# A change to a kernel

A Trainium2 kernel in Tile for eight cores. Each change is traced through the code before it is run; then its result is given, and at the end why.

## The inputs

From the reference program:

~~~python
D_MODEL = 2048
BATCH = 1
SEQ = 256
DEPTH = 1
MIX_WIDTH = D_MODEL
FOURIER_WIDTH = MIX_WIDTH // 2
N_FOURIER_GROUPS = 4
FOURIER_GROUP_DIM = FOURIER_WIDTH // N_FOURIER_GROUPS
ATTN_WIDTH = MIX_WIDTH - FOURIER_WIDTH
HEAD_DIM = 128
N_HEADS = ATTN_WIDTH // HEAD_DIM
WINDOW_DILATIONS = ((128, 1), (512, 4), (2048, 16))
D_FF = 4 * D_MODEL
IN_WIDTH = FOURIER_WIDTH + 3 * ATTN_WIDTH
RMS_EPS = 1e-6
kernel_name = "hybrid_fourier_dilated_alibi_block"
_drawn_inputs = setup_float32
def setup_float32(seed: int = 0) -> dict:
    key = jax.random.key(0)
    ks = jax.random.split(key, 10)
    f32 = jnp.float32
    x = jax.random.normal(ks[0], (BATCH, SEQ, D_MODEL), f32)
    norm_mix_g = 1.0 + 0.02 * jax.random.normal(ks[1], (DEPTH, D_MODEL), f32)
    w_in = jax.random.normal(ks[2], (DEPTH, D_MODEL, IN_WIDTH), f32) * D_MODEL ** -0.5
    w_fourier = jax.random.normal(ks[3], (DEPTH, N_FOURIER_GROUPS, FOURIER_GROUP_DIM, FOURIER_GROUP_DIM), f32) * FOURIER_GROUP_DIM ** -0.5
    w_out = jax.random.normal(ks[4], (DEPTH, MIX_WIDTH, D_MODEL), f32) * MIX_WIDTH ** -0.5
    norm_mlp_g = 1.0 + 0.02 * jax.random.normal(ks[5], (DEPTH, D_MODEL), f32)
    w_up = jax.random.normal(ks[6], (DEPTH, D_MODEL, D_FF), f32) * D_MODEL ** -0.5
    w_down = jax.random.normal(ks[7], (DEPTH, D_FF, D_MODEL), f32) * D_FF ** -0.5
    norm_final_g = 1.0 + 0.02 * jax.random.normal(ks[8], (D_MODEL,), f32)
    return {"x": x, "norm_mix_g": norm_mix_g, "w_in": w_in, "w_fourier": w_fourier,
            "w_out": w_out, "norm_mlp_g": norm_mlp_g, "w_up": w_up, "w_down": w_down,
            "norm_final_g": norm_final_g}
def setup_float32(seed=0):
    import zlib
    import numpy as np
    out = dict(_drawn_inputs(seed))
    spreads = {}
    factors = {'norm_mix_g': 4.899, 'norm_mlp_g': 3.251, 'norm_final_g': 2.863}
    for name, (base, spread) in spreads.items():
        noise = np.random.default_rng([zlib.crc32(name.encode()), seed]).standard_normal(out[name].shape)
        drawn = base * np.exp(spread * noise) if base else spread * noise
        out[name] = __import__('jax').numpy.asarray(drawn.astype(out[name].dtype))
    for name, factor in factors.items():
        out[name] = (out[name] * factor).astype(out[name].dtype)
    return out
def setup_inputs():
    return {k: jnp.asarray(v).astype(jnp.bfloat16) for k, v in setup_float32(0).items()}
~~~

## The kernel

This version passes the check below.

~~~python
import math
from contextlib import ExitStack
import ml_dtypes
import numpy as np
import concourse.bass as bass
from concourse import mybir
from concourse.kernels.custom_comms.mesh import tile_mesh_reducescatter_device
from concourse.libnrt import logical_to_physical_core_id, PhysicalAddress
from concourse.replica_groups import get_dma_mask_from_physical
F32 = mybir.dt.float32
BF16 = mybir.dt.bfloat16
ALU = mybir.AluOpType
ACTF = mybir.ActivationFunctionType
AX = mybir.AxisListType
ENG = mybir.EngineType
EPS = 1e-6
SEQ = 256
ACT_SET = 6
GROUPS = [list(range(8))]
def input_shard_spec():
    c8 = ("core_a", "core_b", "hbm")
    cols = ("hbm", "core_a", "core_b")
    return {
        "x": (None, None, "hbm"),
        "norm_mix_g": (None, "hbm"),
        "w_in": (None, "hbm", None),
        "w_fourier": (None, ("core_a", "core_b"), None, "hbm"),
        "w_out": (None, None, cols),
        "norm_mlp_g": (None, cols),
        "w_up": (None, None, c8),
        "w_down": (None, c8, None),
    }
def _tables():
    s = np.arange(SEQ)
    ang = 2.0 * np.pi * ((s[:, None] * s[None, :]) % SEQ) / SEQ
    cs = np.stack([np.cos(ang) / 16.0, np.sin(ang) / 16.0], axis=1)
    cs = cs[:128]
    dist = np.abs(s[:, None] - s[None, :])
    count = (dist <= 64).astype(np.float64) + (dist % 4 == 0) + (dist % 16 == 0)
    bias = np.empty((8, 128, 2, SEQ))
    for h in range(8):
        b = np.where(count > 0, (2.0 ** -(h + 1)) * dist, 1e30)
        bias[h] = b.reshape(2, 128, SEQ).transpose(1, 0, 2)
    count = count.reshape(2, 128, SEQ).transpose(1, 0, 2)
    bf = ml_dtypes.bfloat16
    return (
        np.ascontiguousarray(cs).astype(bf),
        np.ascontiguousarray(bias).astype(bf),
        np.ascontiguousarray(count).astype(np.uint8),
    )
def kernel(tc, ins, outs):
    nc = tc.nc
    with (
        tc.sbuf_pool(name="sb", bufs=1) as sb,
        tc.psum_pool(name="ps", bufs=1) as ps,
    ):
        _body(tc, nc, ins, outs[0], sb, ps)
def _body(tc, nc, ins, out, sb, ps):
    pe, act, dve, pool, sp = nc.tensor, nc.scalar, nc.vector, nc.gpsimd, nc.sync
    def T(shape, name, dtype=BF16):
        return sb.tile(shape, dtype, name=name)
    def P(bank, shape, dtype=F32):
        return ps.tile(shape, dtype, name=f"p{bank}", tag=f"bank{bank}")
    def after(dma, *insts):
        for i in insts:
            tc.add_manual_dep(
                dma.ins,
                i.ins.name,
                mybir.DependencyInfo(mybir.DependencyClass.Sync, mybir.DependencyReason.DATA),
                reason="load pacing",
            )
        return dma
    cs_d, bias_d, cnt_d = (
        nc.inline_tensor(t, name=n) for t, n in zip(_tables(), ("cs_tab", "bias_tab", "cnt_tab"))
    )
    x = T([128, 2, 1024], "x")
    xT = T([128, 8, SEQ], "xT")
    grow = T([32, 128], "grow")
    gT = T([128, 10], "gT", F32)
    ident = T([128, 128], "ident")
    ident32 = T([128, 128], "ident32", F32)
    ones = T([128, 128], "ones")
    ones32 = T([128, 128], "ones32", F32)
    wq, wk, wu_, wv = (T([128, 8, 256], n) for n in ("wq", "wk", "wu_", "wv"))
    bias = T([128, 2, SEQ], "bias")
    cnt = T([128, 2, SEQ], "cnt", mybir.dt.uint8)
    cs = T([128, 2, 2, SEQ], "cs")
    wf = T([128, 2, 128], "wf")
    wo = T([128, 16, 256], "wo")
    wup = T([128, 2, 4, 2, 1024], "wup")
    wdn = T([128, 4, 8, 512], "wdn")
    g3 = T([64, 512], "g3")
    ssp = T([128, 4], "ssp", F32)
    ssall = T([128, 8, 4], "ssall", F32)
    r_q = T([128, SEQ], "r_q", F32)
    r_k = T([128, SEQ], "r_k", F32)
    r_u = T([128, 2, SEQ], "r_u")
    r_v = T([128, 2, 128], "r_v")
    yf_all = T([128, 8, SEQ], "yf_all")
    ya_all = T([128, 8, SEQ], "ya_all")
    hg_all = [T([128, 8, SEQ], f"hg_all{i}") for i in range(2)]
    ss2_all = T([128, 8, 2], "ss2_all", F32)
    hsel = T([128, 2, 2048], "hsel")
    rs = [T([128, 512], f"rs{c}") for c in range(4)]
    dn0 = T([128, 2048], "dn0")
    f0 = T([64, 512], "f0")
    FIN = ((0, 256), (256, 512))
    fin = [[T([64, 8, b - a], f"fin{t}{a}") for a, b in FIN] for t in range(2)]
    shared1 = [ssall, r_q, r_k, r_u, r_v, yf_all, ya_all, *hg_all, ss2_all]
    shared2 = [*rs, *fin[0], *fin[1]]
    NAMES1 = ["ss", "q", "k", "u", "v", "yf0", "yf1", "ya0", "ya1", "h00", "h01", "h1", "ss2"]
    NAMES2 = ["rs0", "rs1", "rs2", "rs30", "rs31", "rs32", "f0", "f10", "f11", "f12", "f13"]
    S = {}
    def exchanges(names, shared):
        S.clear()
        S.update((n, i) for i, n in enumerate(names))
        return tc.collective(
            replica_groups=GROUPS, shared_outs=[t[:] for t in shared], sems=len(names)
        )
    with tc.manual_schedule(), ExitStack() as stack:
        cc = stack.enter_context(exchanges(NAMES1, shared1))
        def gather(name, dst, src, wait=True):
            inc = cc.remote_dma_broadcast_einops(
                dst, src, remote_sem=cc.sems[S[name]], repeat="R p f -> S p R f"
            )
            if wait:
                cc.wait_inc(cc.sems[S[name]], inc, acquire=[dst])
            return inc
        def a2a(name, dst, src, pattern):
            return cc.remote_dma_broadcast_einops(
                dst, src, remote_sem=cc.sems[S[name]], rearrange=pattern
            )
        chain = []
        def ld(out_, in_, *gates, depth=0):
            i = sp.dma_start(out=out_, in_=in_)
            g = list(gates)
            if depth and len(chain) >= depth:
                g.append(chain[-depth])
            after(i, *g)
            chain.append(i)
            return i
        act.add_instruction(
            mybir.InstLoadActFuncSet(act_func_set_id=ACT_SET, name=nc.get_next_instruction_name())
        )
        xv = ins["x"][0].rearrange("(t p) (h d) -> h p t d", p=128, h=2)
        sp.dma_start(out=x[:, :, 0:512], in_=xv[0])
        act.dma_start(out=x[:, :, 512:1024], in_=xv[1])
        act.dma_start(out=grow[0:8, :], in_=ins["norm_mix_g"].rearrange("o (k p) -> (o k) p", p=128))
        pid_s = sp.partition_id()
        pair_s = sp.snap(pid_s // 2)
        wi = ins["w_in"][0].rearrange("(k p) c -> p k c", p=128)
        wov = ins["w_out"][0].rearrange("(k p) c -> p k c", p=128)
        wupv = ins["w_up"][0].rearrange("(h q c p) f -> p c q h f", h=2, q=4, c=2, p=128)
        wdv = ins["w_down"][0].rearrange("(k p) (c n) -> p c k n", p=128, c=4)
        def load_w(tile, base, *gates, k=slice(0, 8), **kw):
            return ld(tile[:, k, :], wi[:, k, bass.ds(pair_s * 256 + base, 256)], *gates, **kw)
        def load_wo(q, *gates, **kw):
            ld(wo[:, q * 4:q * 4 + 4, :], wov[:, q * 4:q * 4 + 4, :], *gates, **kw)
        def load_up(c, q, h, *gates, **kw):
            ld(wup[:, c, q, h, :], wupv[:, c, q, h, :], *gates, **kw)
        KH = (slice(0, 4), slice(4, 8))
        for kh in KH:
            load_w(wq, 1024, k=kh)
        g3r = T([4, 512], "g3r")
        grow2 = T([2, 128], "grow2")
        sp.dma_start(out=grow2[:], in_=ins["norm_mlp_g"].rearrange("o (k p) -> (o k) p", p=128))
        sp.dma_start(out=g3r[:], in_=ins["norm_final_g"].rearrange("(c f) -> c f", c=4))
        warm = T([128, 512], "warm")
        dve.memset(warm[:], 0.0)
        def fill(bank, n, cols=512):
            p = P(bank, [128, 512])
            for _ in range(n):
                pe.matmul(p[:, 0:cols], lhsT=warm[:, 0:128], rhs=warm[:, 0:cols], start=True, stop=True)
        fill(7, 5)
        pool.memset(ones32[:], 1.0)
        epst = T([128, 1], "epst", F32)
        dve.memset(epst[:], EPS)
        dve.memset(ones[:], 1.0)
        pid_v = dve.partition_id()
        par_v = dve.snap(pid_v % 2)
        oth_v = dve.snap((pid_v + 1) % 2)
        quart_v = dve.snap(pid_v // 2)
        pool.affine_select(
            out=ident32[:], in_=ones32[:], pattern=[[-1, 128]], compare_op=ALU.is_equal,
            fill=0.0, base=0, channel_multiplier=1,
        )
        dve.tensor_copy(ident[:], ident32[:])
        sel = T([128, 68], "sel")
        dve.memset(sel[:], 0.0)
        e16 = T([128, 16], "e16", F32)
        dve.tensor_reduce(e16[:], ident32[:].rearrange("p (r a) -> p a r", a=16), AX.X, ALU.add)
        dve.tensor_copy(sel[:].rearrange("p (a c) -> p a c", c=4)[:, 0:16, 3], e16[:])
        b16 = T([64, 16], "b16", F32)
        dve.tensor_reduce(b16[:], ident32[0:64, 0:64].rearrange("p (a c) -> p a c", c=4), AX.X, ALU.add)
        e4 = T([4, 16, 4], "e4")
        dve.tensor_copy(e4[:], ident[0:4, 0:4].rearrange("p (o c) -> p o c", o=1).to_broadcast([4, 16, 4]))
        gsum = T([64, 16, 4], "gsum", F32)
        dve.tensor_copy(gsum[:], b16[:].rearrange("p (a o) -> p a o", o=1).to_broadcast([64, 16, 4]))
        def inv_sqrt(dst, ssum):
            n = dst.shape[0]
            act.activation(dst[:], ssum[:], ACTF.Ln, scale=1.0 / 2048.0, bias=epst[0:n, :])
            act.activation(dst[:], dst[:], ACTF.Exp, scale=-0.5)
        scr = T([128, 1024], "scr")
        scr2 = T([128, 1024], "scr2")
        def sq_act(t, h):
            act.activation(
                scr[:, 0:512], x[:, t, h * 512:(h + 1) * 512], ACTF.Square,
                accum_out=ssp[:, 2 * h + t:2 * h + t + 1],
            )
        gps = P(6, [128, 16], BF16)
        xps = [P(0, [128, 4, SEQ], BF16), P(1, [128, 2, SEQ], BF16), P(2, [128, 2, SEQ], BF16)]
        xps_k = [xps[0][:, k, :] for k in range(4)] + [xps[1 + k // 2][:, k % 2, :] for k in range(4)]
        def xtrans(k):
            for t in range(2):
                pe.transpose(
                    xps_k[k][:, t * 128:(t + 1) * 128], x[:, t, k * 128:(k + 1) * 128], ident[:]
                )
        def xt_dve(k):
            return dve.tensor_scalar(xT[:, k, :], xps_k[k], gT[:, k:k + 1], None, ALU.mult)
        for k in range(4):
            xtrans(k)
        g_tr = pe.transpose(gps[:, 0:8], grow[0:8, :], ident[0:8, 0:8])
        for k in range(4, 8):
            xtrans(k)
        def sq_dve(t, h):
            return dve.scalar_tensor_tensor(
                scr2[:, 0:512], x[:, t, h * 512:(h + 1) * 512], 1.0, x[:, t, h * 512:(h + 1) * 512],
                ALU.mult, ALU.mult, accum_out=ssp[:, 2 * h + t:2 * h + t + 1],
            )
        for h in range(2):
            sq_act(0, h)
            sq_ev = sq_dve(1, h)
        gather("ss", ssall[:], ssp[:])
        dve.tensor_copy(gT[:, 0:8], gps[:, 0:8])
        for k in range(4):
            xt_dve(k)
        for k in range(4, 8):
            act.activation(xT[:, k, :], xps_k[k], ACTF.Copy, scale=gT[:, k:k + 1])
        load_w(wk, 2048, g_tr, k=KH[0])
        load_w(wk, 2048, k=KH[1])
        for kh in KH:
            load_w(wu_, 0, k=kh, depth=4)
        ld(wf[:], ins["w_fourier"][0, 0].rearrange("(k p) e -> p k e", p=128), depth=4)
        ld(cs[:, 0], cs_d[:], depth=4)
        ld(bias[:], bias_d[bass.ds(pid_s, 1)].rearrange("o p t k -> (o p) t k"), depth=4)
        sst = T([128, 4], "sst", F32)
        dve.tensor_tensor(sst[:], ssall[:, 0, :], ssall[:, 1, :], ALU.add)
        dve.tensor_tensor(sst[:, 0:2], sst[:, 0:2], sst[:, 2:4], ALU.add)
        inv = T([128, 2], "inv", F32)
        inv_sqrt(inv, sst[:, 0:2])
        dinv = T([128, 2, 128], "dinv", F32)
        dve.tensor_scalar(dinv[:, 0, :], ident32[:], inv[:, 0:1], None, ALU.mult)
        act.activation(dinv[:, 1, :], ident32[:], ACTF.Copy, scale=inv[:, 1:2])
        xres = T([128, 2, 256], "xres")
        dve.tensor_copy(xres[:], x[:, :, bass.ds(quart_v * 256, 256)])
        KO = (0, 1, 2, 3, 4, 5, 6, 7)
        def proj_j(p, w, j, ks=KO):
            for k in ks:
                i = pe.matmul(
                    p[:, j, :], lhsT=w[:, k, j * 128:(j + 1) * 128], rhs=xT[:, k, :],
                    start=(k == 0), stop=(k == 7),
                )
            return i
        def send(*items):
            for arm in tc.SwitchCoreId([ENG.Pool], n=128):
                base = arm.logical - arm.logical % 8
                rank = arm.logical % 8
                peer = logical_to_physical_core_id(base + (rank ^ 1))
                pa = PhysicalAddress.from_phys(peer)
                mask = get_dma_mask_from_physical(arm.pa.phys, peer)
                for name, dst, src in items:
                    cc.remote_dma(
                        dst[:], src(1 - rank % 2), remote_sem=cc.sems[S[name]],
                        pid=pa.pnc, routing_id=pa.rid, dma_engine_mask=mask,
                    )
            for name, dst, _ in items:
                cc.wait_inc(cc.sems[S[name]], 16, acquire=[dst[:]])
        q_ps = P(3, [128, 2, SEQ])
        for k in (0, 4, 1, 2, 5, 3, 6, 7):
            for j in range(2):
                pe.matmul(
                    q_ps[:, j, :], lhsT=wq[:, k, j * 128:(j + 1) * 128], rhs=xT[:, k, :],
                    start=(k == 0 and j == 0), stop=(k == 7 and j == 1),
                )
        for sgn in range(2):
            act.activation(
                cs[:, 1].rearrange("p n (k a) -> p n k a", a=2)[:, :, :, sgn],
                cs[:, 0].rearrange("p n (k a) -> p n k a", a=2)[:, :, :, sgn],
                ACTF.Copy, scale=1.0 - 2.0 * sgn,
            )
        k_ps = P(2, [128, 2, SEQ])
        proj_j(k_ps, wk, 0, KO[:4])
        ips = P(6, [128, SEQ])
        pe.matmul(
            ips[:], lhsT=ones32[:], rhs=dinv[:].rearrange("p t c -> p (t c)"), start=True, stop=True
        )
        invb = T([128, 1, SEQ], "invb", F32)
        dve.tensor_copy(invb[:, 0, :], ips[:])
        q_own, q_snd, k_own, k_snd = (T([128, 1, SEQ], n, F32) for n in ("q_own", "q_snd", "k_own", "k_snd"))
        qs = -(128.0 ** -0.5)
        dve.scalar_tensor_tensor(q_snd[:], q_ps[:, bass.ds(oth_v, 1), :], qs, invb[:], ALU.mult, ALU.mult)
        dve.scalar_tensor_tensor(q_own[:], q_ps[:, bass.ds(par_v, 1), :], qs, invb[:], ALU.mult, ALU.mult)
        proj_j(k_ps, wk, 0, KO[4:])
        k_mm = proj_j(k_ps, wk, 1)
        load_w(wv, 3072, k=slice(0, 2), depth=4)
        load_w(wv, 3072, k_mm, k=slice(2, 4))
        k_ev = dve.tensor_tensor(k_snd[:], k_ps[:, bass.ds(oth_v, 1), :], invb[:], ALU.mult)
        dve.tensor_tensor(k_own[:], k_ps[:, bass.ds(par_v, 1), :], invb[:], ALU.mult)
        load_w(wv, 3072, k=KH[1])
        ld(cnt[:], cnt_d[:])
        load_wo(0)
        u_ps = P(4, [128, 2, SEQ])
        um = T([128, 2, SEQ], "um")
        for j in range(2):
            proj_j(u_ps, wu_, j)
        um_ev = act.activation(um[:], u_ps[:], ACTF.Copy)
        load_wo(1, um_ev)
        load_wo(2)
        load_wo(3)
        send(("q", r_q, lambda o: q_snd[:, 0, :]), ("k", r_k, lambda o: k_snd[:, 0, :]))
        qT = T([128, SEQ], "qT", F32)
        kT = T([128, SEQ], "kT", F32)
        dve.tensor_tensor(qT[:], q_own[:, 0, :], r_q[:], ALU.add)
        dve.tensor_tensor(kT[:], k_own[:, 0, :], r_k[:], ALU.add)
        s_ps = [P(t, [128, SEQ]) for t in range(2)]
        def soft_exp(t):
            act.activation(p_[:, t, :], s_sb[:, t, :], ACTF.Exp, scale=-1.0, bias=nm[:, t:t + 1])
        nm = T([128, 2], "nm", F32)
        den = T([128, 2], "den", F32)
        s_sb = T([128, 2, SEQ], "s_sb", F32)
        p_ = T([128, 2, SEQ], "p_")
        pm = T([128, 2, SEQ], "pm")
        pn = T([128, 2, SEQ], "pn")
        for t in range(2):
            pe.matmul(s_ps[t][:], lhsT=qT[:, t * 128:(t + 1) * 128], rhs=kT[:], start=True, stop=True)
            dve.tensor_tensor_reduce(
                s_sb[:, t, :], s_ps[t][:], bias[:, t, :], 1.0, 3.0e38, ALU.add, ALU.min, nm[:, t:t + 1]
            )
            if t == 0:
                soft_exp(t)
        send(("u", r_u, lambda o: um[:]))
        uT = T([128, 2, SEQ], "uT")
        uT_ev = dve.tensor_tensor(uT[:], um[:], r_u[:], ALU.add)
        ab_ps = P(5, [128, 2, 256])
        for m in range(2):
            for n in range(2):
                for k in range(2):
                    pe.matmul(
                        ab_ps[:, m, n * 128:(n + 1) * 128], lhsT=cs[:, k, n, m * 128:(m + 1) * 128],
                        rhs=wf[:, k, :], start=(k == 0), stop=(k == 1),
                    )
        ab = T([128, 2, 256], "ab")
        act.activation(ab[:, :, 0:128], ab_ps[:, :, 0:128], ACTF.Copy)
        act.activation(ab[:, :, 128:256], ab_ps[:, :, 128:256], ACTF.Copy, scale=-1.0)
        soft_exp(1)
        for t in range(2):
            dve.scalar_tensor_tensor(
                pm[:, t, :], p_[:, t, :], 1.0, cnt[:, t, :], ALU.mult, ALU.mult,
                accum_out=den[:, t:t + 1],
            )
            dve.reciprocal(den[:, t:t + 1], den[:, t:t + 1])
            dve.tensor_scalar(pn[:, t, :], pm[:, t, :], den[:, t:t + 1], None, ALU.mult)
        v_snd = T([128, 2, 128], "v_snd")
        v = T([128, 2, 128], "v")
        v_ps = [P(7, [128, 256]), P(3, [128, 256])]
        def values(t):
            for k in range(8):
                pe.matmul(
                    v_ps[t][:], lhsT=xT[:, k, t * 128:(t + 1) * 128], rhs=wv[:, k, :],
                    start=(k == 0), stop=(k == 7),
                )
            return dve.tensor_scalar(
                v_snd[:, t, :], v_ps[t][:, bass.ds(oth_v * 128, 128)], inv[:, t:t + 1], None, ALU.mult
            )
        load_up(0, 0, 0, uT_ev)
        values(0)
        pq_ps = P(2, [128, 2, 256])
        pq = T([128, 2, 256], "pq")
        for t in range(2):
            for m in range(2):
                pe.matmul(
                    pq_ps[:, t, :], lhsT=uT[:, m, t * 128:(t + 1) * 128], rhs=ab[:, m, :],
                    start=(m == 0), stop=(m == 1),
                )
        for t in range(2):
            act.activation(pq[:, t, :], pq_ps[:, t, :], ACTF.Copy, scale=inv[:, t:t + 1])
        values(1)
        send(("v", r_v, lambda o: v_snd[:]))
        TOK = (slice(0, 128), slice(128, 256))
        yf_ps = P(0, [128, SEQ])
        for t in range(2):
            for n in range(2):
                i = pe.matmul(
                    yf_ps[:], lhsT=pq[:, t, n * 128:(n + 1) * 128], rhs=cs[:, t, n, :],
                    start=(t == 0 and n == 0), stop=(t == 1 and n == 1),
                )
                yf_mm = i if t + n == 0 else yf_mm
        ld(wup[:, 0, 0, 1, 0:512], wupv[:, 0, 0, 1, 0:512], yf_mm)
        yf = T([128, SEQ], "yf")
        act.activation(yf[:], yf_ps[:], ACTF.Copy)
        for t in range(2):
            gather(f"yf{t}", yf_all[:, :, TOK[t]], yf[:, TOK[t]])
        pt_ps = [P(1, [128, 2, 128], BF16), P(2, [128, 2, 128], BF16)]
        o_ps = [P(0, [128, 128]), P(2, [128, 128])]
        pT = [T([128, 2, 128], f"pT{t}") for t in range(2)]
        ya = T([128, SEQ], "ya")
        for t in range(2):
            for kt in range(2):
                pe.transpose(pt_ps[t][:, kt, :], pn[:, t, kt * 128:(kt + 1) * 128], ident[:])
        dve.tensor_copy(pT[0][:], pt_ps[0][:])
        act.activation(pT[1][:], pt_ps[1][:], ACTF.Copy)
        for t in range(2):
            dve.scalar_tensor_tensor(
                v[:, t, :], v_ps[t][:, bass.ds(par_v * 128, 128)], inv[:, t:t + 1], r_v[:, t, :],
                ALU.mult, ALU.add,
            )
        h_ps = [[P(4, [128, 128])[:], P(5, [128, 128])[:]]]
        h1 = P(6, [128, SEQ])
        h_ps.append([h1[:, TOK[0]], h1[:, TOK[1]]])
        for c in range(2):
            for t in range(2):
                pe.matmul(
                    h_ps[c][t], lhsT=xres[:, t, c * 128:(c + 1) * 128], rhs=ident[:],
                    start=(c == 0 or t == 0), stop=False,
                )
        for t in range(2):
            for kt in range(2):
                pe.matmul(o_ps[t][:], lhsT=v[:, kt, :], rhs=pT[t][:, kt, :], start=(kt == 0), stop=(kt == 1))
            ya_ev = dve.tensor_copy(ya[:, TOK[t]], o_ps[t][:])
            gather(f"ya{t}", ya_all[:, :, TOK[t]], ya[:, TOK[t]])
        g2_ps = P(1, [128, 2], BF16)
        pe.transpose(g2_ps[:], grow2[:], ident[0:2, 0:2])
        dve.tensor_copy(gT[:, 8:10], g2_ps[:])
        g3_ps = P(7, [64, 512])
        pe.matmul(g3_ps[:], lhsT=e4[:].rearrange("p a c -> p (a c)"), rhs=g3r[:], start=True, stop=True)
        act.activation(g3[:], g3_ps[:], ACTF.Copy)
        ld(wup[:, 0, 0, 1, 512:1024], wupv[:, 0, 0, 1, 512:1024], ya_ev)
        load_up(0, 1, 0)
        def wo_part(out_, c, part, cols=slice(0, SEQ), last=False):
            src = ya_all if part else yf_all
            for r in range(8):
                pe.matmul(
                    out_, lhsT=wo[:, part * 8 + r, c * 128:(c + 1) * 128], rhs=src[:, r, cols],
                    start=False, stop=(last and r == 7),
                )
        hg = [T([128, SEQ], f"hg{c}") for c in range(2)]
        hb = [T([128, SEQ], f"hb{c}") for c in range(2)]
        hsq = [T([128, SEQ], f"hsq{c}") for c in range(2)]
        def h0_out(t):
            wo_part(h_ps[0][t], 0, 1, TOK[t], True)
            ev = dve.tensor_scalar(hg[0][:, TOK[t]], h_ps[0][t], gT[:, 8:9], None, ALU.mult)
            gather(f"h0{t}", hg_all[0][:, :, TOK[t]], hg[0][:, TOK[t]])
            act.activation(hsq[0][:, TOK[t]], h_ps[0][t], ACTF.Square)
            act.activation(hb[0][:, TOK[t]], h_ps[0][t], ACTF.Copy)
            return ev
        wo_part(h_ps[0][0], 0, 0, TOK[0])
        wo_part(h_ps[1][0], 1, 0, TOK[0])
        wo_part(h_ps[0][1], 0, 0, TOK[1])
        h0_out(0)
        hg0_ev = h0_out(1)
        load_up(0, 1, 1, hg0_ev)
        load_up(0, 2, 0)
        load_up(0, 2, 1)
        wo_part(h_ps[1][1], 1, 0, TOK[1])
        wo_part(h1[:], 1, 1, last=True)
        hg_ev = dve.tensor_scalar(hg[1][:], h1[:], gT[:, 9:10], None, ALU.mult)
        gather("h1", hg_all[1][:], hg[1][:])
        act.activation(hsq[1][:], h1[:], ACTF.Square)
        act.activation(hb[1][:], h1[:], ACTF.Copy)
        a_ps = [P(b, [128, 2, SEQ]) for b in (0, 1, 2, 3)]
        aT = T([128, 8, SEQ], "aT")
        def up(c, q, h, f, cols=slice(0, SEQ), start=False):
            pe.matmul(
                a_ps[f // 2][:, f % 2, cols], lhsT=wup[:, c, q, h, f * 128:(f + 1) * 128],
                rhs=hg_all[c][:, q * 2 + h, cols], start=start and f % 2 == 0,
                stop=(c == 1 and q == 3 and h == 1 and f % 2 == 1),
            )
        for t in range(2):
            for h in range(2):
                for f in range(8):
                    up(0, 0, h, f, TOK[t], t == 0 and h == 0)
        load_up(0, 3, 0, hg_ev)
        for c in range(2):
            for q in range(3 - 3 * c, 4):
                for h in range(2):
                    if (c, q, h) != (0, 3, 0):
                        load_up(c, q, h, depth=5)
        for c in range(4):
            for hh in range(2):
                ld(wdn[:, c, hh * 4:hh * 4 + 4, :], wdv[:, c, hh * 4:hh * 4 + 4, :], depth=3)
        for q in range(1, 4):
            for h in range(2):
                for f in range(8):
                    up(0, q, h, f)
        ht_ps = P(7, [128, 2, SEQ], BF16)
        for t in range(2):
            for c in range(2):
                pe.transpose(
                    ht_ps[:, t, c * 128:(c + 1) * 128], hb[c][:, t * 128:(t + 1) * 128], ident[:]
                )
        for t in range(2):
            dve.memset(hsel[:, t, :], 0.0)
        dve.tensor_copy(hsel[:, :, bass.ds(par_v * 1024 + quart_v * 256, 256)], ht_ps[:])
        s2_ps = P(4, [128, 2])
        for t in range(2):
            for c in range(2):
                pe.matmul(
                    s2_ps[:, t:t + 1], lhsT=hsq[c][:, t * 128:(t + 1) * 128], rhs=ones[:, 0:1],
                    start=(c == 0), stop=(c == 1),
                )
        s2 = T([128, 2], "s2", F32)
        act.activation(s2[:], s2_ps[:], ACTF.Copy)
        gather("ss2", ss2_all[:], s2[:])
        for q in range(2):
            for h in range(2):
                for f in range(8):
                    up(1, q, h, f)
        arb = [T([128, 2, SEQ], f"ar{i}", F32) for i in range(2)]
        for p2 in range(4):
            for q in range(2, 4):
                for h in range(2):
                    for f in (2 * p2, 2 * p2 + 1):
                        up(1, q, h, f)
            ap = a_ps[p2][:]
            ar = arb[p2 % 2]
            act.activation(ar[:], ap, ACTF.Relu)
            dve.tensor_tensor(aT[:, 2 * p2:2 * p2 + 2, :], ap, ar[:], ALU.mult)
        sc2 = T([128, 2], "sc2", F32)
        dve.tensor_reduce(sc2[:], ss2_all[:].rearrange("p r t -> p t r"), AX.X, ALU.add)
        dve.tensor_scalar(sc2[:], sc2[:], 1.0 / 2048.0, EPS, ALU.mult, ALU.add)
        rs2 = T([128, 2], "rs2", F32)
        dve.reciprocal(rs2[:], sc2[:])
        banks = [4, 5, 6, 7]
        def down(p, t, c, ks, cols=slice(0, 512)):
            for k in ks:
                pe.matmul(
                    p[:], lhsT=aT[:, k, t * 128:(t + 1) * 128], rhs=wdn[:, c, k, cols],
                    start=(k == 0), stop=(k == 7),
                )
        dn_late = []
        def down_out(p, t, c, name=None, cols=slice(0, 512)):
            a, b = cols.start, cols.stop
            d = dn0[:, c * 512 + a:c * 512 + b] if t == 0 else T([128, b - a], f"dn{c}{a}")[:]
            i = dve.scalar_tensor_tensor(
                d, p[:], rs2[:, t:t + 1], hsel[:, t, c * 512 + a:c * 512 + b], ALU.mult, ALU.add
            )
            if t == 1 and c == 0:
                dn_late.append(d)
            elif t == 1:
                inc = a2a(name, rs[c][:, cols], d, "R (S a) f -> S (R a) f")
                cc.wait_inc(cc.sems[S[name]], inc, acquire=[rs[c][:, cols]])
            return i
        BASE = (0, 384, 512)
        f_ps = [P(1, [64, 384]), P(2, [64, 128])]
        def fin_add(c, banks_=(0, 1)):
            for bk in banks_:
                pe.matmul(
                    f_ps[bk][:], lhsT=sel[:, 3 - c:67 - c], rhs=rs[c][:, BASE[bk]:BASE[bk + 1]],
                    start=(c == 0), stop=(c == 3),
                )
        fss_t = [T([64, 2], f"fss{t}", F32) for t in range(2)]
        fg = s_sb[0:64].rearrange("p t k -> p (t k)")
        fsq = T([64, 512], "fsq")
        def fin_square(t, bk):
            a, b = (0, 512) if t == 0 else BASE[bk:bk + 2]
            f = f0[:] if t == 0 else f_ps[bk][:]
            act.activation(fsq[:, a:b], f, ACTF.Square, accum_out=fss_t[t][:, bk:bk + 1])
            if t == 1:
                dve.tensor_tensor(fg[:, a:b], f, g3[:, a:b], ALU.mult)
        def fin_norm(t):
            g_ps = P(3, [64, 1])
            n = t + 1
            for h in range(n):
                pe.matmul(
                    g_ps[:], lhsT=gsum[:].rearrange("p a c -> p (a c)"), rhs=fss_t[t][:, h:h + 1],
                    start=(h == 0), stop=(h == n - 1),
                )
            fi = T([64, 1], f"fi{t}", F32)
            inv_sqrt(fi, g_ps)
            return fi
        def fin_out(t, fi):
            inc = 0
            for i, (a, b) in enumerate(FIN):
                fo = T([64, b - a], f"fo{t}{a}")
                if t == 0:
                    dve.scalar_tensor_tensor(
                        fo[:], f0[:, a:b], fi[:, 0:1], g3[:, a:b], ALU.mult, ALU.mult
                    )
                    inc += gather("f0", fin[0][i][:], fo[:], wait=False)
                else:
                    dve.tensor_scalar(fo[:], fg[:, a:b], fi[:, 0:1], None, ALU.mult)
                    for j in range(2):
                        r = slice(j * 32, j * 32 + 32)
                        gather(f"f1{2 * i + j}", fin[1][i][r], fo[r])
            if t == 0:
                cc.wait_inc(cc.sems[S["f0"]], inc, acquire=[f[:] for f in fin[0]])
        def fin_store(eng, t, i, r0=0, r1=64):
            a, b = FIN[i]
            return eng.dma_start(
                out=out[0, t * 128:(t + 1) * 128, :].rearrange(
                    "(r a) (c f) -> (a c) r f", a=16, c=4
                )[r0:r1, :, a:b],
                in_=fin[t][i][r0:r1],
            )
        n_down = [0]
        def down_bank():
            n_down[0] += 1
            return banks[(n_down[0] - 1) % 4]
        def down_full(t, c, mid=None):
            p = P(down_bank(), [128, 512])
            down(p, t, c, range(4))
            if mid:
                mid()
            down(p, t, c, range(4, 8))
            return down_out(p, t, c, f"rs{c}")
        down_full(0, 0)
        down_full(1, 0)
        down_full(0, 1)
        down_full(0, 2)
        down_full(0, 3)
        stack.close()
        tile_mesh_reducescatter_device(
            tc, f0[:], dn0[:], "R (S a) (c f) -> S (a c) f", sizes={"f": 512}, replica_groups=GROUPS
        )
        cc = stack.enter_context(exchanges(NAMES2, shared2))
        inc = a2a("rs0", rs[0][:], dn_late[0], "R (S a) f -> S (R a) f")
        cc.wait_inc(cc.sems[S["rs0"]], inc, acquire=[rs[0][:]])
        down_full(1, 1)
        down_full(1, 2)
        for i, (a, b) in enumerate(((0, 256), (256, 384), (384, 512))):
            p = P(down_bank(), [128, b - a])
            down(p, 1, 3, range(8), slice(a, b))
            down_out(p, 1, 3, f"rs3{i}", slice(a, b))
        fin_square(0, 0)
        fin_out(0, fin_norm(0))
        fin_store(sp, 0, 0)
        fin_store(act, 0, 1)
        for c in range(3):
            fin_add(c)
        for bk in range(2):
            fin_add(3, (bk,))
            fin_square(1, bk)
        fin_out(1, fin_norm(1))
        for j in range(4):
            fin_store(act if j % 2 else sp, 1, j // 2, j % 2 * 32, j % 2 * 32 + 32)
~~~

## The check

Each version is built for the chip and then run in the instruction-level simulator with its race detector on. The run must end, and the outputs must be finite and agree with the reference within bounds. A version can fail by a data race, a semaphore race, a deadlock, NaN or inf, wrong values, a read of memory that it has not written, or a refusal by the build. The simulator fills memory that was never written with NaN and refuses most reads of bytes that still belong to an earlier tile. Tile gives a tile its slot at its first write; tiles of one tag take their slots in the order in which the code first writes them, while other ready work may be reordered; a deadlock over slots is found when the kernel is built.

## Change 1, to the kernel above

~~~diff
--- before.py
+++ after.py
@@ -4,7 +4,6 @@
 import numpy as np
 import concourse.bass as bass
 from concourse import mybir
-from concourse.kernels.custom_comms.mesh import tile_mesh_reducescatter_device
 from concourse.libnrt import logical_to_physical_core_id, PhysicalAddress
 from concourse.replica_groups import get_dma_mask_from_physical
 F32 = mybir.dt.float32
@@ -106,16 +105,18 @@
     f0 = T([64, 512], "f0")
     FIN = ((0, 256), (256, 512))
     fin = [[T([64, 8, b - a], f"fin{t}{a}") for a, b in FIN] for t in range(2)]
-    shared1 = [ssall, r_q, r_k, r_u, r_v, yf_all, ya_all, *hg_all, ss2_all]
-    shared2 = [*rs, *fin[0], *fin[1]]
-    NAMES1 = ["ss", "q", "k", "u", "v", "yf0", "yf1", "ya0", "ya1", "h00", "h01", "h1", "ss2"]
-    NAMES2 = ["rs0", "rs1", "rs2", "rs30", "rs31", "rs32", "f0", "f10", "f11", "f12", "f13"]
+    shared1 = [ssall, r_q, r_k, r_u, r_v, yf_all, ya_all, *hg_all]
+    rdy_all = T([128, 8, 2], "rdy_all")
+    shared2 = [ss2_all, rdy_all, f0, *rs, *fin[0], *fin[1]]
+    NAMES1 = ["ss", "q", "k", "u", "v", "yf0", "yf1", "ya0", "ya1", "h00", "h01", "h1"]
+    NAMES2 = ["ss2", "rdy", "half0", "rs0", "rs1", "rs2", "rs30", "rs31", "rs32", "f0", "f10", "f11", "f12", "f13"]
     S = {}
-    def exchanges(names, shared):
+    def exchanges(names, shared, sources=()):
         S.clear()
         S.update((n, i) for i, n in enumerate(names))
         return tc.collective(
-            replica_groups=GROUPS, shared_outs=[t[:] for t in shared], sems=len(names)
+            replica_groups=GROUPS, shared_outs=[t[:] for t in shared],
+            shared_ins=[t[:] for t in sources], sems=len(names),
         )
     with tc.manual_schedule(), ExitStack() as stack:
         cc = stack.enter_context(exchanges(NAMES1, shared1))
@@ -467,6 +468,8 @@
         gather("h1", hg_all[1][:], hg[1][:])
         act.activation(hsq[1][:], h1[:], ACTF.Square)
         act.activation(hb[1][:], h1[:], ACTF.Copy)
+        stack.close()
+        cc = stack.enter_context(exchanges(NAMES2, shared2, [dn0]))
         a_ps = [P(b, [128, 2, SEQ]) for b in (0, 1, 2, 3)]
         aT = T([128, 8, SEQ], "aT")
         def up(c, q, h, f, cols=slice(0, SEQ), start=False):
@@ -537,16 +540,13 @@
                     p[:], lhsT=aT[:, k, t * 128:(t + 1) * 128], rhs=wdn[:, c, k, cols],
                     start=(k == 0), stop=(k == 7),
                 )
-        dn_late = []
         def down_out(p, t, c, name=None, cols=slice(0, 512)):
             a, b = cols.start, cols.stop
             d = dn0[:, c * 512 + a:c * 512 + b] if t == 0 else T([128, b - a], f"dn{c}{a}")[:]
             i = dve.scalar_tensor_tensor(
                 d, p[:], rs2[:, t:t + 1], hsel[:, t, c * 512 + a:c * 512 + b], ALU.mult, ALU.add
             )
-            if t == 1 and c == 0:
-                dn_late.append(d)
-            elif t == 1:
+            if t == 1:
                 inc = a2a(name, rs[c][:, cols], d, "R (S a) f -> S (R a) f")
                 cc.wait_inc(cc.sems[S[name]], inc, acquire=[rs[c][:, cols]])
             return i
@@ -618,13 +618,13 @@
         down_full(0, 1)
         down_full(0, 2)
         down_full(0, 3)
-        stack.close()
-        tile_mesh_reducescatter_device(
-            tc, f0[:], dn0[:], "R (S a) (c f) -> S (a c) f", sizes={"f": 512}, replica_groups=GROUPS
+        inc = gather("rdy", rdy_all[:], dn0[:, 2046:2048], wait=False)
+        cc.wait_inc(cc.sems[S["rdy"]], inc, acquire=[rdy_all[:]], block_collective=True)
+        inc = cc.remote_dma_broadcast_einops(
+            f0[:], dn0[:], remote_sem=cc.sems[S["half0"]], reduce="R (S a) (c f) -> S (a c) f",
+            op=ALU.add, sizes={"f": 512},
         )
-        cc = stack.enter_context(exchanges(NAMES2, shared2))
-        inc = a2a("rs0", rs[0][:], dn_late[0], "R (S a) f -> S (R a) f")
-        cc.wait_inc(cc.sems[S["rs0"]], inc, acquire=[rs[0][:]])
+        cc.wait_inc(cc.sems[S["half0"]], inc, acquire=[f0[:]], acquire_for_writing=[dn0[:]])
         down_full(1, 1)
         down_full(1, 2)
         for i, (a, b) in enumerate(((0, 256), (256, 384), (384, 512))):
~~~

### Trace

1. Hunks in order.
 a. The import of `tile_mesh_reducescatter_device` goes.
 b. `ss2_all` moves from `shared1` to `shared2`, which also gains `rdy_all` ([128, 8, 2] bf16) and `f0`. `NAMES1` shrinks from 13 to 12 names. `NAMES2` grows from 11 to 14 with "ss2", "rdy" and "half0". `exchanges` takes `sources` and passes `shared_ins`.
 c. The first group closes and the second opens directly after the "h1" work, with `dn0` as a source.
 d. `dn_late` goes; `down_out` sends for every c when t == 1.
 e. Between `down_full(0, 3)` and `down_full(1, 1)`, the close, library reduce-scatter, reopening and late "rs0" are replaced by a "rdy" gather, a blocking wait, a reducing exchange of `dn0` into `f0`, and a wait that also acquires `dn0` for writing.

2. Removed import and names. The only call of `tile_mesh_reducescatter_device` goes in hunk e. `dn_late` was read only in the removed "rs0" lines, and its append goes too. No dangling name remains.

3. Do closures reach the right group? `gather`, `a2a` and `down_out` read `cc` from `_body` when called, and `cc = stack.enter_context(exchanges(NAMES2, shared2, [dn0]))` rebinds that variable. `S` is cleared and refilled in place. First-group uses run from `gather("ss", ...)` to `gather("h1", ...)`: ss, q, k, u, v, yf0, yf1, ya0, ya1, h00, h01, h1. That is 12 names, matching `sems=len(names)`. After the reopening come ss2 = 0, rdy = 1, half0 = 2, rs0 = 3, rs1 = 4, rs2 = 5, rs30 to rs32 = 6 to 8, f0 = 9 and f10 to f13 = 10 to 13. Every name used falls within those 14. The key "f0" and the tile `f0` are different objects; "half0" guards the tile.

4. Is a first-group receive outstanding at the close? Each `gather` there has `wait=True`, and each `send` ends in `cc.wait_inc(..., 16, ...)`. "h1" acquires all of `hg_all[1]` before `stack.close()`. Later `up` matmuls read `hg_all` as local memory, and the second group's shared list does not contain it. Peers in the second group therefore do not write what PE still reads.

5. Does each second-group receive tile have its writer before its reader? `gather("ss2", ss2_all[:], s2[:])` follows the opening, and `sc2` reads it after the waiting gather. `rdy_all` receives 8 slices of [128, 2] from `dn0[:, 2046:2048]`; its pattern "R p f -> S p R f" gives [128, 8, 2], and nothing computes with it. `f0` is read first in `fin_square(0, 0)`, after the "half0" wait. `rs[0]` is read by `fin_add(0)`, far after its own wait.

6. The early "rs0". The tail runs (0,0), (1,0), (0,1), (0,2), (0,3). At (1,0), `down_full` passes `f"rs{c}"` = "rs0" with the full slice of 512. `d` is tile "dn00", a name distinct from "dn0". `a2a` reads it after the DVE write, and the wait counts the returned `inc`. `rs[0]` is in `shared2`, already open. Every core sends "rs0" before waiting on it, and its predecessors are local matmuls plus "ss2", which every core also sends before waiting. No cycle appears.

7. Is all of `dn0` written when a peer reads it? Columns 0:512, 512:1024, 1024:1536 and 1536:2048 come from DVE in `down_full(0, 0..3)`. "rdy" reads columns 2046:2048, which only the (0,3) instruction writes. Its gather waits for that instruction, fourth of the four writes to `dn0`. The Trainium skill states that the VectorE queue is strict FIFO, so the earlier three precede it. Each core's notice therefore stands for its whole `dn0`.

8. Does the reducing read wait for all notices? `cc.wait_inc(cc.sems[S["rdy"]], inc, acquire=[rdy_all[:]], block_collective=True)` uses the count returned by the gather, so it covers all the sends it describes, and the flag names later collective work as held. The reduction follows in code. A core with a lagging peer stays behind that peer's "rdy". The body of the collective class is not printed; the names and the semaphore support this order.

9. Shapes of the reduction. Source: (S a) = 128 with S = 8 and a = 16; (c f) = 2048 with f = 512 and c = 4. Output: (a c) = 64 by f = 512, equal to `f0` [64, 512]. R is absent on the right and is summed with `ALU.add`. This is the removed call's pattern, operands and `sizes`. Could concurrent accumulates lose additions? The Trainium skill warns that another write between an accumulate's read and write is lost, and it also lists elementwise reduction of streams in the SDMA's collective unit. How this exchange lowers is not printed, so no fault can be rested on it.

10. Are `dn0` bytes overwritten while peers read? After (0,3), no line writes `dn0`: the remaining `down_out` calls have t = 1 and use separate tiles "dn10", "dn20", "dn30" and so on. "half0" only tells a core that its own result has arrived, yet no reuse follows here, so a slow peer reads stable data.

11. Is opening with `shared_ins=[dn0]` before its first write a fault? The declaration lets peers read it; the printed reads are "rdy" (own core) and the reduction, both after all four column writes. Whether the builder treats the declaration itself as a read, or wants an acquire before the local writes, is not printed. `acquire_for_writing=[dn0[:]]` shows that such ownership is tracked, leaving some risk of a refusal or a reported race.

12. Engines and space. `rdy_all` adds 32 bytes per partition. No PSUM tag or bank order changes: `down_bank` still gives 4, 5, 6, 7, 4 for the first five calls, then 5 and 6 for (1,1) and (1,2). "f0" is sent after `fin_norm(0)`, which needs "half0", with all cores in the same order. The "rdy" and "half0" waits form no loop, since "rdy" needs only local down work and "rs0".

13. Weighing. Shapes, names, semaphore counts and orders close on the printed lines. The riskiest new access is a peer's read of `dn0` in the reduction; the blocking "rdy" wait, whose payload comes from the last-written columns, closes it. What remains is the unseen handling of an early `shared_ins`. The forecast is that the version passes.

Verdict before the run: it passes the check (chance of passing: 70 in 100).

### Result

The version deadlocked.

~~~text
concourse.bass_interp.DeadlockException: Deadlock detected!
Tile rs2_1237 (needed by I-1238, InstReciprocal from kernel.py::535) is waiting for a slot of tag 'rs2' (without tag= or offset=, a tile's tag is its name) of pool 'sb' (bufs=1); all of that tag's slots are held by rs2_134.
Tile p4_1287 (needed by I-1288, InstMatmult from kernel.py::539) is waiting for a slot of tag 'bank4' of pool 'ps' (bufs=1); all of that tag's slots are held by p4_1244.
If the tiles on a line above must be live at the same time, raise bufs= for their tag or give some of them another tag.
Core 0, ins I-1253, InstTensorScalarPtr from kernel.py::546 deadlocked waiting for instruction I-1238, InstReciprocal from kernel.py::535 to complete in instruction I-1253
Core 0, ins I-1264, InstTensorScalarPtr from kernel.py::546 deadlocked waiting for instruction I-1238, InstReciprocal from kernel.py::535 to complete in instruction I-1264
Core 0, ins I-1264, InstTensorScalarPtr from kernel.py::546 deadlocked waiting for instruction I-1253, InstTensorScalarPtr from kernel.py::546 to start in instruction I-1264
Core 0, ins I-1265, InstRemoteDMABroadcastHostgenTriggerAnt from kernel.py::131 deadlocked waiting for instruction I-1264, InstTensorScalarPtr from kernel.py::546 to complete in instruction I-1265
Core 0, ins I-1266, InstRemoteWaitInc from kernel.py::551 deadlocked waiting for instruction I-1265, InstRemoteDMABroadcastHostgenTriggerAnt from kernel.py::131 to complete in instruction I-1266
Core 0, ins I-1276, InstTensorScalarPtr from kernel.py::546 deadlocked waiting for instruction I-1264, InstTensorScalarPtr from kernel.py::546 to start in instruction I-1276
~~~

## Trying a fix

The first message line shows small tile `rs2_1237`, first written by reciprocal I-1238, waiting for the one slot of tag 'rs2', held by `rs2_134`. Without a tag, the name is the tag. Both `rs[2]`, named by `f"rs{c}"`, and `T([128, 2], "rs2", F32)` are called "rs2". Change 1 opens the second group, with `*rs` in `shared2`, before that reciprocal, so `rs[2]` likely takes the slot there. Its last reader is `fin_add(2)`, behind every `down_out`, and each `down_out` reads the small tile. This is a cycle. The bank4 line follows: `p4_1244` cannot be drained by I-1253, so the fifth bank request, `p4_1287`, waits. A repair can give the two live tiles separate tags. Renaming the scale tile keeps the early group; no other SBUF name clashes.

~~~diff
--- before.py
+++ after.py
@@ -532,5 +532,5 @@
         dve.tensor_reduce(sc2[:], ss2_all[:].rearrange("p r t -> p t r"), AX.X, ALU.add)
         dve.tensor_scalar(sc2[:], sc2[:], 1.0 / 2048.0, EPS, ALU.mult, ALU.add)
-        rs2 = T([128, 2], "rs2", F32)
+        rs2 = T([128, 2], "rinv2", F32)
         dve.reciprocal(rs2[:], sc2[:])
         banks = [4, 5, 6, 7]
~~~

The reciprocal gets its own slot, so I-1253 and later `down_out` calls can run and free their banks. The new tag takes 8 bytes per partition before padding, and a count of the printed tiles stays below the 208 KiB budget. The remaining risk is what the deadlock hid: the early `shared_ins` declaration of `dn0`, and the race detector's view of the peers' pulls behind "rdy". Those orders look sound on the printed lines. Chance of passing: 72 in 100.

The patched version passed the check.

The run confirms that separate tags end the cycle and that the early group, with `dn0` as a source, passes the check; the patched version was not run on a chip. The patch cures the fault and gives up no overlap and no part of the change. Its cost is one small SBUF slot. Renaming the receive tiles at `f"rs{c}"` would part the two tags equally well.

## Why change 1 failed

The deciding rule comes from the message: without `tag=` or `offset=`, a tile's tag is its name, and this pool has `bufs=1`. In the passing kernel the same two names stood. There the second group opened after `down_full(0, 3)`, so the statistic took the slot first. Its remaining readers need only PE and DVE work, not the second group, so it could be released (inferred from the order).

The build stops while the instructions are being ordered, so no program exists and nothing reaches a chip.

The trace in hindsight. Step 6 compared `"dn00"` with "dn0" for a name clash but made no such comparison for `rs`. Step 12 then stated "No PSUM tag or bank order changes" and never looked at SBUF tags, although moving the opening changed which same-named tile comes first. Step 6's "No cycle appears" is false: the "rs0" send I-1265 needs I-1264, which reads the statistic, and the statistic is in the slot cycle. Step 13's closing of "names" and "orders" falls with this. The risk that steps 11 and 13 saw in the early `shared_ins` did not show: the patched version keeps that declaration and passed.

Other corrections: the waits listed in step 4 do not by themselves show that no receive is outstanding at the close, since such a wait declares a count and holds this core's later uses of the acquired buffer; the step's last point, that the second group's list leaves out `hg_all`, stands. Step 10 says "half0" only tells a core that its own result has arrived. A reducing broadcast is a pull, and its semaphore counts the peers' reads of this core's `dn0` (64), so the wait does guard the source. Step 12's "needs only local down work" is incomplete, because "rdy" also needs every peer's notice. In that pull no peer writes into this core's `f0`, so step 9's worry could concern only the receiver's own additions, whose lowering is not printed.

To carry over. When a change moves the first use of a tile, here a shared receive tile declared at a collective's opening, compare its name, formatted names included, with every other tile in a `bufs=1` pool, and check that the earlier holder can be released without needing the later one.
